# A change to a kernel

A Trainium2 kernel in raw Bass. Each change is traced through the code before it is run; then its result is given, and at the end why.

## The inputs

From the reference program:

~~~python
D_MODEL = 1024
BATCH = 1
SEQ = 256
DEPTH = 1
GRID_W = 64
CTX_LEN = 256
N_MOD = 6
EPS = 1e-6
MLA_HEADS = 4
MLA_Q_RANK = 256
MLA_KV_RANK = 128
MLA_NOPE = 128
MLA_ROPE = 64
MLA_V = 128
MLA_QK = MLA_NOPE + MLA_ROPE
ROPE_AXIS = MLA_ROPE // 2
ROPE_BASE = 10000.0
Q_BLOCK = 128
ML_HEADS = 4
ML_QK = 64
ML_V = 128
ML_CHUNK = 64
CONV_W = 3
FGATE_BIAS_LO = 3.0
FGATE_BIAS_HI = 6.0
MLA_COLS = MLA_Q_RANK + MLA_KV_RANK + MLA_ROPE
ML_COLS = 2 * ML_HEADS * ML_QK + 2 * ML_HEADS * ML_V + 4 * ML_HEADS
IN_COLS = MLA_COLS + ML_COLS
MIX_WIDTH = MLA_HEADS * MLA_V + ML_HEADS * ML_V
PEER_HEADS = 8
N_KEYS = 128
N_EXPERTS = N_KEYS * N_KEYS
PEER_DK = 256
PEER_DKH = PEER_DK // 2
PEER_TOPK = 16
PEER_BLOCK = 128
DEPTH_2 = 2
HEAD_DIM = 64
N_ATTN_HEADS = 8
ATTN_WIDTH = N_ATTN_HEADS * HEAD_DIM
DILATED_PATTERNS = ((128, 1), (512, 4), (2048, 16))
ROPE_THETA = 10000.0
NEG_INF = -1e30
N_DELTA_HEADS = 4
DELTA_DK = 128
DELTA_DV = 128
DELTA_K_WIDTH = N_DELTA_HEADS * DELTA_DK
def setup_inputs(seed=0):
    out = dict(first_inputs(seed))
    for name, value in second_inputs(seed + 1).items():
        if name != "x":
            out[name + "_2"] = value
    return out
def setup_inputs(seed=0):
    import zlib
    import numpy as np
    out = dict(_drawn_inputs(seed))
    spreads = {}
    factors = {'g_norm1': 8.0,
     'g_cq': 8.0,
     'g_ckv': 8.0,
     'g_qn': 8.0,
     'g_kn': 8.0,
     'b_igate': 64.0,
     'g_mlstm': 51.064,
     'g_norm2': 22.992,
     'ffn_conv_b_2': 26.751,
     'dn_norm_w_2': 8.0,
     'norm_pre_mix_2': 4.618,
     'norm_post_mix_2': 7.254,
     'norm_pre_ffn_2': 5.313,
     'norm_post_ffn_2': 7.549}
    for name, (base, spread) in spreads.items():
        noise = np.random.default_rng([zlib.crc32(name.encode()), seed]).standard_normal(out[name].shape)
        drawn = base * np.exp(spread * noise) if base else spread * noise
        out[name] = __import__('jax').numpy.asarray(drawn.astype(out[name].dtype))
    for name, factor in factors.items():
        out[name] = (out[name] * factor).astype(out[name].dtype)
    return out
~~~

## The kernel

This version passes the check below. Parts that the changes do not touch are left out, as marked.

~~~python
from contextlib import ExitStack
import numpy as np
import concourse.bass as bass
from concourse import mybir
F32 = mybir.dt.float32
U32 = mybir.dt.uint32
ALU = mybir.AluOpType
ACT = mybir.ActivationFunctionType
AX = mybir.AxisListType
P = 128
D = 1024
KT = D // P
SEQ, CTX = 256, 256
ALL = SEQ + CTX
EPS = 1e-6
# ... lines 16 to 24 left out
DH = 4
# ... lines 26 to 33 left out
IDENT = 0
# ... lines 35 to 43 left out
BASE = NCONST
# ... lines 45 to 90 left out
def program(nc, a, out):
    with ExitStack() as ctx:
        sems = {}
        def sem(name):
            if name not in sems:
                sems[name] = ctx.enter_context(nc.semaphore(name))
            return sems[name]
        X = ctx.enter_context(nc.sbuf_tensor("residual", [P, 2, D], F32))
        XT = ctx.enter_context(nc.sbuf_tensor("activations_T", [P, KT * ALL], F32))
        RING = ctx.enter_context(nc.sbuf_tensor("weight_ring", [P, WSLOTS, SLOT], F32))
# ... lines 101 to 104 left out
        PS = ctx.enter_context(nc.psum_tensor("psum", [P, 8, 512], F32))
# ... lines 106 to 119 left out
        ident = v(IDENT, P)
# ... lines 121 to 205 left out
        XTP = v(0, KT, SEQ, of=XT)
# ... lines 207 to 212 left out
        Z2 = v(BASE + 5120, 2, 512)
# ... lines 214 to 217 left out
        TQ = v(BASE + 9216, 3, 2, 512)
# ... lines 219 to 221 left out
        TI = v(C0, 8, P)
        TU = v(C0 + 1024, 8, P)
# ... lines 224 to 242 left out
        TB = [v(at_, 3, 4, 2 * P) for at_ in (BASE + 2048, C0 + 8192)]
# ... lines 244 to 246 left out
        ASUM2 = [v(BASE + 3072, 4, P), v(BASE + 3584, 4, P), v(2048, 4, P, of=XT), v(2560, 4, P, of=XT)]
        CVT = [v(at_, 3, 4, 2 * P) for at_ in (BASE + 9216, C0, BASE + 9216)]
        CVB = [v(at_, 2, 2, SEQ) for at_ in (C0 + 6656, C0 + 5120, C0 + 6656)]
        VP1, VP5, VP35, VU2, VU3 = (v(C0 + 11264 + 256 * n, 2, P) for n in range(5))
# ... lines 251 to 263 left out
        SS, MS, RS, HALF, MX, SM, RC, MN = (small(32) for _ in range(8))
# ... lines 265 to 277 left out
        AE, GT, BT, GC, ST1, ST2 = small(4), *(small(2, 4) for _ in range(5))
# ... lines 279 to 334 left out
        for L in range(DEPTH):
# ... lines 336 to 347 left out
        for L in range(DEPTH):
# ... lines 349 to 362 left out
        d_full, d_free, a_full, a_free = sem("d_full"), sem("d_free"), sem("a_full"), sem("a_free")
        block = ctx.enter_context(nc.Block())
        @block.tensor
        def _(pe):
            mm, turn = nc.tensor.matmul, nc.tensor.transpose
            c = {"d": 0, "a": 0, "w": 0}
            def bank_d():
                c["d"] += 1
                if c["d"] > 4:
                    pe.wait_ge(d_free, c["d"] - 4)
                return PS[:, (c["d"] - 1) % 4, :]
            def bank_a():
                c["a"] += 1
                if c["a"] > 4:
                    pe.wait_ge(a_free, c["a"] - 4)
                return PS[:, 4 + (c["a"] - 1) % 4, :]
# ... lines 379 to 383 left out
            def was_read(ring, back=0):
                last_read[ON_PE[c["w"] - 1 - back]] = (ring, c[ring])
# ... lines 386 to 780 left out
            for L in range(DEPTH):
# ... lines 782 to 789 left out
                def row_products(bank, half, tiles, k0, t0, columns, j0, f0):
                    e = slice(half * 256, half * 256 + 256)
                    for k in range(4):
                        ins = mm(bank[:, e], tiles[:, k0 + k, t0:t0 + P], columns[:, j0 + k, f0:f0 + 256], start=k == 0, stop=k == 3)
                    return ins
# ... lines 795 to 822 left out
                def attend():
# ... lines 824 to 832 left out
                    if 1 <= h <= PAIRS:
                        pe.wait_ge(sem("at_p"), PAIRS * L + h)
                        for e in range(2):
                            o = bank_a()
                            for s in range(3):
                                ins = turn(o[:, s * P:(s + 1) * P], ETMP[:, (h - 1) % 2, e, s, :], ident)
                            ins.then_inc(a_full, 1)
                        turned.append(c["a"])
                    if h >= 2:
                        h -= 2
                        pe.wait_ge(a_free, turned[h])
                        o = bank_a()
# ... lines 845 to 852 left out
                t1, t2, t4 = (V2T[:, n, :, :] for n in range(3))
                o = bank_d()
                row_products(o, 0, XTP, 0, 0, w, 0, 0)
                row_products(o, 1, XTP, 4, 0, w, 4, 0).then_inc(d_full, 1)
                m["values"] = c["d"]
# ... lines 858 to 864 stand in the diff
                    for g in range(2):
                        o = bank_a()
                        for q in range(4):
                            f, i = 2 * g + q // 2, q % 2
                            ins = turn(o[:, q * P:(q + 1) * P], QKR[:, wh, i, f * P:(f + 1) * P], ident)
# ... lines 870 to 872 left out
                row_products(o, 0, ASUM2[1], 0, 0, t2, 0, 0)
                row_products(o, 1, ASUM2[2], 0, 0, w, 0, 256).then_inc(d_full, 1)
                o = bank_d()
                row_products(o, 0, XTP, 4, P, t4, 0, 0).then_inc(d_full, 1)
                was_read("d")
                pe.wait_ge(a_free, m["qkt"])
                attend()
                zw = weights(520)
                o = bank_a()
                for k in range(KT):
                    g = 32 * (k % 4)
                    ins = mm(o[g:g + 32, 0:SEQ], zw[:, k, 488:520], XTP[:, k, :], start=k < 4, stop=k >= 4)
                ins.then_inc(a_full, 1)
                m["ba_groups"] = c["a"]
                def rates():
                    pe.wait_ge(sem("four_ready"), 1)
                    pe.wait_ge(a_free, m["ba_groups"])
                    o = bank_a()
# ... lines 891 to 900 left out
                def decays_spread():
                    pe.wait_ge(d_free, m["gc"])
                    for g in range(2):
                        o = bank_d()
                        for q in range(4):
                            h, i = 2 * g + q // 2, q % 2
                            ins = turn(o[:, q * P:(q + 1) * P], GC[:, i, h:h + 1].to_broadcast([P, P]), ident)
                        ins.then_inc(d_full, 1)
                m["tq"] = []
                def columns_turned(wh):
                    pe.wait_ge(sem("cv_silu"), 6 * L + 2 * wh + 2)
                    for i in range(2):
                        o = bank_a()
                        for h in range(DH):
                            ins = turn(o[:, h * P:(h + 1) * P], CV[:, wh * 4 + h, i * P:(i + 1) * P], ident)
                        ins.then_inc(a_full, 1)
                        m["tq"].append(c["a"])
                m["conv"] = []
                for b in range(3):
                    w = weights(512)
                    t1, t2, t4 = (CVT[b][:, n, :, :] for n in range(3))
                    o = bank_d()
                    products(o, 0, 0, 0, w, XTP[:, 0:4, 0:P])
                    products(o, 1, 4, 0, w, XTP[:, 4:8, 0:P]).then_inc(d_full, 1)
                    m["conv"].append(c["d"])
# ... lines 926 to 932 stand in the diff
                    attend()
                    if b == 2:
# ... lines 935 to 962 stand in the diff
                    b, i = next(piece)
                    o = bank_d()
                    for k in range(4):
                        ins = mm(o, MIX2[:, k, i * P:(i + 1) * P], wout[b][:, k, :], start=k == 0, stop=k == 3)
                    ins.then_inc(d_full, 1)
                pe.wait_ge(sem("bt_ready"), L + 1)
                for i in range(2):
                    o = bank_a()
                    for h in range(DH):
                        ins = turn(o[:, h * P:(h + 1) * P], ST2[:, i, h:h + 1].to_broadcast([P, P]), ident)
# ... lines 973 to 977 left out
                def by_keys(F, pieces=((0, 0), (1, 1), (1, 0))):
                    for i, j in pieces:
                        o = bank_d()
                        for h in range(DH):
# ... lines 982 to 985 left out
                pe.wait_ge(sem("t_init"), L + 1)
# ... lines 987 to 996 left out
                def below(lv, half):
                    if lv == 1:
                        pe.wait_ge(sem("am_second"), 2 * L + half + 1)
                    elif lv < 6:
                        pe.wait_ge(sem("am_ready"), 4 * L + lv - 1)
# ... lines 1002 to 1042 left out
                pe.wait_ge(sem("vb_ready"), L + 1)
# ... lines 1044 to 1105 left out
                for b in range(FBLK):
# ... lines 1107 to 1124 left out
                    if b:
                        made = 4 * fast_block(L, b)
                        t1, t2, t4 = (TB[b % 2][:, n, :, :] for n in range(3))
                        o = bank_d()
                        products(o, 0, 0, 0, w, XTP[:, 0:4, 0:P])
                        products(o, 1, 4, 0, w, XTP[:, 4:8, 0:P]).then_inc(d_full, 1)
# ... lines 1131 to 1135 left out
                        products(o, 1, 0, 0, t1, ASUM[0]).then_inc(d_full, 1)
# ... lines 1137 to 1142 left out
                        products(o, 0, 0, 0, t4, XTP[:, 4:8, P:2 * P]).then_inc(d_full, 1)
# ... lines 1144 to 1196 left out
        def _(sp):
# ... lines 1198 to 1203 left out
            def first_load(b):
                for k in range(4):
                    dst, src = first_piece(b, k)
                    sp.dma_start(dst, src).then_inc(sem(f"first_in{b}_{k}"), 16)
# ... lines 1208 to 1211 left out
            sp.dma_start(BROW[:, :], ba[:, 0:2 * D].to_broadcast([2, 2 * D])).then_inc(sem("brow_in"), 16)
# ... lines 1213 to 1215 left out
            sp.dma_start(ident, a["consts"][:, IDENT:IDENT + P]).then_inc(sem("ident_in"), 16)
# ... lines 1217 to 1223 left out
            sp.dma_start(GB[:, :], a["gate_bias"].to_broadcast([P, 16])).then_inc(sem("small_in"), 16)
# ... lines 1225 to 1228 left out
            sp.dma_start(AB2[:, :, :], a["decay"].to_broadcast([P, 16]).rearrange("p (l n) -> p l n", l=DEPTH)).then_inc(sem("small_in"), 16)
# ... lines 1230 to 1232 left out
            for dst, piece in ((MODB[:, 0, :], 2), (MODB[:, 1, :], 3), (MODB[:, 2, :], 4), (MODB[:, 3, :], 5)):
                sp.dma_start(dst, ba[:, piece * D:(piece + 1) * D].to_broadcast([P, D])).then_inc(sem("modb_in"), 16)
# ... lines 1235 to 1248 left out
        def _(pool):
            nc.gpsimd.memset(HALF[:, :], -0.5).then_inc(sem("half"), 1)
            pool.wait_ge(sem("half"), 1)
            norm = iter(range(1, 100))
            def rsqrt(n, lo=0):
                pool.wait_ge(sem("ms_ready"), next(norm))
                nc.gpsimd.tensor_tensor(RS[:, lo:n], MS[:, lo:n], HALF[:, lo:n], ALU.pow).then_inc(sem("rs_ready"), 1)
# ... lines 1256 to 1258 left out
            for lo, hi, name in ((0, QR, "g_cq"), (QR, QR + KVR, "g_ckv"), (384, 576, "g_qn"), (576, 768, "g_kn")):
                pool.dma_start(GAIN[:, lo:hi], a[name].to_broadcast([P, hi - lo])).then_inc(sem("gain_in"), 16)
            pool.dma_start(GOUT[:, :], a["g_mlstm"].to_broadcast([P, 512])).then_inc(sem("gout_in"), 16)
# ... lines 1262 to 1305 left out
            for L in range(DEPTH):
# ... lines 1307 to 1319 left out
                for lv in range(2, 6):
                    if lv == 2:
                        pool.wait_ge(d_free, m["level"][0])
                    if lv > 2:
                        pool.wait_ge(d_full, m["level"][lv - 2])
                    nc.gpsimd.tensor_tensor(AM[:, lv % 2, :, :], AT[:, 0:2, :, :].rearrange("p s h j -> p (s h) j"),
                                            level[:, lv, :].unsqueeze(1).to_broadcast([P, 8, P]), ALU.mult).then_inc(sem("am_ready"), 1)
# ... lines 1327 to 1352 left out
        def _(act):
            af = nc.scalar.activation
            c = {"a": 0}
            def full():
                c["a"] += 1
                act.wait_ge(a_full, c["a"])
                return PS[:, 4 + (c["a"] - 1) % 4, :]
            def squares(jobs):
# ... lines 1361 to 1364 left out
                ins.then_inc(sem("ss_ready"), 1)
# ... lines 1366 to 1370 left out
            ins.then_inc(sem("ss_ready"), 1)
# ... lines 1372 to 1391 left out
            ins.then_inc(sem("ss_ready"), 1)
# ... lines 1393 to 1404 left out
            for f in range(4):
                n = at["ml_qk"][f]
                act.wait_ge(d_full, n)
                act.mul(qkf[f], PS[:, (n - 1) % 4, 0:SEQ if f < 2 else ALL], CONVW[:, f, 1:2]).then_inc(sem("centre_tap"), 1)
# ... lines 1409 to 1454 left out
            def head_squares(i, hp, o):
# ... lines 1456 to 1461 left out
                if hp:
                    act.drain().then_inc(sem("ss_ready"), 1)
# ... lines 1464 to 1501 left out
            for n, (i, hp) in enumerate(BATCHES[:3]):
                exponentials(n)
                mla()
                if n == 2:
# ... lines 1506 to 1510 left out
                    ins.then_inc(sem("ss_ready"), 1)
# ... lines 1512 to 1527 left out
            def output_taken():
                for b in range(2):
                    n = at["out1"] - 1 + b
                    act.wait_ge(d_full, n)
                    act.copy(MIX1[b], PS[:, (n - 1) % 4, :]).then_inc(d_free, 1)
            coming = {4: output_taken, 5: lambda: scores(0, 1), 24: lambda: queries(0, 2), 31: lambda: scores(0, 2),
                      38: lambda: h2_turned(1), 46: lambda: queries(0, 3), 54: lambda: scores(0, 3), 12: lambda: pick_exp(1), 29: lambda: pick_exp(2)}
            def turned(i):
                for h in range(2):
                    o = full()
                    act.copy(XTP[:, 4 * h:4 * h + 4, i * P:(i + 1) * P], o.rearrange("p (k t) -> p k t", k=4)).then_inc(a_free, 1)
            for n in range(2 * PICKS):
# ... lines 1540 to 1577 left out
                act.mul(DIAG[:, j % ND, :], ident, PICKW[:, i, m:m + 1]).then_inc(sem("diag"), 1)
            for L in range(DEPTH):
# ... lines 1580 to 1586 left out
                part = "p (g t) -> p g t"
                act.wait_ge(d_full, m["values"])
                act.copy(VP1, PS[:, (m["values"] - 1) % 4, 0:256].rearrange(part, g=2)).then_inc(sem("cv_copy"), 1)
                act.wait_ge(d_full, m["values"] + 1)
                act.copy(VP5, PS[:, m["values"] % 4, 256:512].rearrange(part, g=2)).then_inc(sem("cv_copy"), 1)
# ... lines 1592 to 1622 left out
                def column_squares(wh):
                    for i in range(2):
                        o = full()
                        for h in range(DH):
                            n = wh * 8 + i * 4 + h
                            act.drain()
# ... lines 1629 to 1635 stand in the diff
                            ins = act.mul(CV[:, n, :], CVB[b][:, f, g, :], CW2[:, L, n, 3:4])
                        ins.then_inc(sem("cv_tap"), 1)
                for b in range(3):
# ... lines 1639 to 1645 stand in the diff
                    if b == 0:
                        o = full()
                        ob = o[:, 0:16].rearrange("p (i n) -> p i n", i=2)
                        act.copy(BT[:, :, :], ob[:, :, 0:4])
                        act.copy(ST1[:, :, :], ob[:, :, 4:8]).then_inc(a_free, 1)
# ... lines 1651 to 1655 left out
                    if b == 1:
                        act.wait_ge(sem("sp_in"), L + 1)
                        af(ST2[:, :, :], ST1[:, :, :], ACT.Abs)
                        af(AE[:, :], AB2[:, L, 0:4], ACT.Exp)
                        af(BT[:, :, :], BT[:, :, :], ACT.Exp, scale=-1.0)
                        act.drain()
                        af(ST2[:, :, :], ST2[:, :, :], ACT.Exp, scale=-1.0).then_inc(sem("sp_exp"), 1)
                        attend()
                        act.wait_ge(sem("sp_plus1"), L + 1)
                        af(ST2[:, :, :], ST2[:, :, :], ACT.Ln).then_inc(sem("sp_ln"), 1)
                        silus(0, 2)
                    if b == 2:
                        column_squares(0)
                silus(2, 4)
                def columns_turned(wh):
# ... lines 1671 to 1692 stand in the diff
                    act.copy(T[:, 4 * half:4 * half + 4, :], o[:, 0:4 * width].rearrange("p (h j) -> p h j", h=4)).then_inc(a_free, 1)
                for half in range(2):
                    heads_of(TW, half, 64)
                for lv in range(1, 6):
                    for half in range(2):
                        heads_of(TU, half, P)
                        if lv < 5:
# ... lines 1700 to 1703 left out
                for i in range(2):
                    o = full()
                    squares([(v(C0 + 3072 + (4 * i + h) * P, P), o[:, h * P:(h + 1) * P], i * 4 + h) for h in range(DH)])
# ... lines 1707 to 1714 left out
                def halves(i, half):
                    for h in range(2):
                        e = slice(h * 512, h * 512 + 512)
                        ins = af(YSQ[:, e], half(h), ACT.Square, accum_out=SS[:, 16 + 2 * i + h:17 + 2 * i + h])
                    ins.then_inc(sem("ss_ready"), 1)
# ... lines 1720 to 1737 left out
                for b in range(FBLK):
                    if b:
                        first = m["fast"][b]
                        act.wait_ge(d_full, first)
                        act.copy(CP1, PS[:, (first - 1) % 4, 0:2 * P].rearrange("p (g t) -> p g t", g=2)).then_inc(sem("fast_copy"), 1)
                        act.wait_ge(d_full, first + 1)
                        act.copy(CP5, PS[:, first % 4, 2 * P:4 * P].rearrange("p (g t) -> p g t", g=2)).then_inc(sem("fast_copy"), 1)
# ... lines 1745 to 1766 left out
                act.copy(CQ1, PS[:, 4 + m["acc"] % 4, :]).then_inc(sem("out_copied"), 1)
                out_squares(0, 0, 1)
                act.wait_ge(sem("acc_full"), 4 * L + 4)
                act.copy(CQ5, PS[:, 4 + (m["acc"] + 3) % 4, :]).then_inc(sem("out_copied"), 1)
                out_squares(0, 1, 2).then_inc(sem("ss_ready"), 1)
# ... lines 1772 to 1778 left out
                out_squares(1, 0, 4).then_inc(sem("ss_ready"), 1)
# ... lines 1780 to 1783 left out
        def _(dve):
            tt, ts, stt, ttr = nc.vector.tensor_tensor, nc.vector.tensor_scalar, nc.vector.scalar_tensor_tensor, nc.vector.tensor_tensor_reduce
            copy = nc.vector.tensor_copy
            c = {"d": 0, "norm": 0}
            def full():
                c["d"] += 1
                dve.wait_ge(d_full, c["d"])
                return PS[:, (c["d"] - 1) % 4, :]
            def mean_of(parts):
                c["norm"] += 1
                dve.wait_ge(sem("ss_ready"), c["norm"])
                for lo, hi, width in parts:
                    ins = ts(MS[:, lo:hi], SS[:, lo:hi], 1.0 / width, EPS, ALU.mult, ALU.add)
                ins.then_inc(sem("ms_ready"), 1)
            def rsqrt_of_mean(parts):
                mean_of(parts)
                dve.wait_ge(sem("rs_ready"), c["norm"])
            def bcast(ap, at_, shape):
                return ap.unsqueeze(at_).to_broadcast(shape)
# ... lines 1803 to 1830 left out
            def tokens_normed(lo, hi):
                rsqrt_of_mean([(lo, hi, D)])
                for n in range(lo, hi):
                    ts(HN[:, n, :], X[:, n, :] if n < 2 else XC[:, n - 2, :], RS[:, n:n + 1], None, ALU.mult).then_inc(sem("hn_ready"), 1)
            def tokens_scaled(which, e, ready):
                for k in range(5):
                    ts(XTv[:, k, e], XTv[:, k, e], MSC[:, k, which:which + 1], MSH[:, k, which:which + 1], ALU.mult, ALU.add).then_inc(sem(ready), 1)
# ... lines 1838 to 1859 left out
            tt(FOUR, FOUR, ident[:, 120:128], ALU.add).then_inc(sem("four_ready"), 1)
# ... lines 1861 to 1884 left out
            tt(LT2[:, :, :], GATE[:, :, 8:16], bcast(GB[:, 8:16], 1, [P, 4, 8]), ALU.add).then_inc(sem("fx_ready"), 1)
# ... lines 1886 to 1901 left out
            dve.wait_ge(sem("rs_ready"), c["norm"])
# ... lines 1903 to 1937 left out
            def mla_probabilities():
                u = next(mla_early, None)
                if u is not None:
# ... lines 1941 to 1943 left out
                    ts(EXPS[:, (u - 1) % 2, :], EXPS[:, (u - 1) % 2, :], RC[:, u - 1:u], None, ALU.mult).then_inc(sem("mla_p"), 1)
            def mla():
                u = next(mla_step)
                if u < 8:
# ... lines 1948 to 1951 left out
                    ts(MX[:, u:u + 1], MN[:, u:u + 1], -float(QK) ** -0.5, None, ALU.mult).then_inc(sem("mla_max"), 1)
# ... lines 1953 to 1958 left out
            ts(LT1[:, :, :], LT1[:, :, :], 1.0, None, ALU.add).then_inc(sem("lf_plus1"), 1)
# ... lines 1960 to 1972 left out
            def gate(i):
                dve.wait_ge(sem("rs_ready"), c["norm"])
# ... lines 1975 to 1981 left out
            def h2_end(i):
                dve.wait_ge(sem("rs_ready"), c["norm"])
                dve.drain()
                for h in range(2):
                    e = slice(h * 512, h * 512 + 512)
                    stt(H2[i][:, e], H2[i][:, e], RS[:, i:i + 1], MODB[:, 1, e], ALU.mult, ALU.add).then_inc(sem("h2_ready"), 1)
# ... lines 1988 to 2006 left out
            def search(k):
# ... lines 2008 to 2042 left out
                tt(gw, BEST[:, 0:n, :], BEST[:, 0:n, 0:1].to_broadcast([P, n, TOPK]), ALU.subtract).then_inc(sem("best_ready"), 1)
            def pick_softmax(k):
# ... lines 2045 to 2052 left out
                tt(gw, gw, bcast(SUM2[:, 0:n], 2, [P, n, TOPK]), ALU.mult).then_inc(sem("g_pick"), 1)
            def pre_norm(i, loads):
# ... lines 2055 to 2058 left out
                ts(HN2[:, i, :], HN2[:, i, :], RS[:, i:i + 1], None, ALU.mult).then_inc(sem("hn2_ready"), 1)
            def post_norm(i, weighted_by_gain):
                c["norm"] += 1
                dve.wait_ge(sem("ss_ready"), c["norm"])
                ts(MS[:, i:i + 1], SS[:, 16 + 2 * i:17 + 2 * i], 1.0 / D, EPS, ALU.mult, ALU.add)
                dve.drain()
                stt(MS[:, i:i + 1], SS[:, 17 + 2 * i:18 + 2 * i], 1.0 / D, MS[:, i:i + 1], ALU.mult, ALU.add).then_inc(sem("ms_ready"), 1)
                weighted_by_gain()
                dve.wait_ge(sem("rs_ready"), c["norm"])
                dve.drain()
                stt(X[:, i, :], MON[:, i, :], RS[:, i:i + 1], X[:, i, :], ALU.mult, ALU.add).then_inc(sem("x_ready"), 1)
# ... lines 2070 to 2080 left out
            def add_row(n):
# ... lines 2082 to 2086 left out
                if n in opened:
                    ts(ACC, row, w, None, ALU.mult).then_inc(sem("v_added"), 1)
# ... lines 2089 to 2098 left out
            for n, (i, hp) in enumerate(BATCHES):
# ... lines 2100 to 2113 left out
                ts(FLO[:, :], FLO[:, :], 88.0, None, ALU.min).then_inc(sem("ml_max"), 1)
# ... lines 2115 to 2144 left out
                if n == 2:
# ... lines 2146 to 2157 left out
                    dve.wait_ge(sem("ss_ready"), c["norm"])
                    ts(MS[:, 0:1], SS[:, 16:17], 1.0 / D, EPS, ALU.mult, ALU.add)
                    dve.drain()
                    stt(MS[:, 0:1], SS[:, 17:18], 1.0 / D, MS[:, 0:1], ALU.mult, ALU.add).then_inc(sem("ms_ready"), 1)
# ... lines 2162 to 2177 left out
            for n in range(2 * PICKS):
# ... lines 2179 to 2213 left out
                if n == AHEAD - 4:
                    dve.wait_ge(sem("rs_ready"), c["norm"])
                    ts(HN2[:, 0, :], HN2[:, 0, :], RS[:, 0:1], None, ALU.mult).then_inc(sem("hn2_ready"), 1)
# ... lines 2217 to 2241 left out
            for L in range(DEPTH):
# ... lines 2243 to 2247 left out
                def quarter_sums(w, t1, t2, t4, done):
                    b11, b12, b21, b22 = (w[:, k:k + 4, f:f + 256] for k in (0, 4) for f in (0, 256))
                    tt(t1, b12, b11, ALU.subtract).then_inc(done, 1)
                    dve.drain()
                    yield
                    tt(b12, b22, b12, ALU.subtract).then_inc(done, 1)
                    tt(t2, b22, t1, ALU.subtract).then_inc(done, 1)
                    dve.drain()
                    yield
                    tt(t4, t2, b21, ALU.subtract).then_inc(done, 1)
# ... lines 2258 to 2267 left out
                def block_of(n, width=512):
                    n = ON_PE[at["mix_w"][L] + n]
                    dve.wait_ge(sem(f"w_in{SLOTS[n]}"), landed[n])
                    return slot8(SLOTS[n], width)
                def conv_weight_sums(b):
                    w = block_of(2 + b)
                    yield from quarter_sums(w, *(CVT[b][:, n, :, :] for n in range(3)), sem("cv_sums"))
                part = "p (g t) -> p g t"
                def first_sums(c11, copied, count):
                    o = full()
                    dve.wait_ge(copied, count + 1)
                    dve.drain()
                    tt(c11, o[:, 2 * P:4 * P].rearrange(part, g=2), VP1, ALU.add).then_inc(d_free, 1)
                    o = full()
                    dve.wait_ge(copied, count + 2)
                    tt(VP35, o[:, 0:2 * P].rearrange(part, g=2), VP5, ALU.add).then_inc(d_free, 1)
                def last_sums(c12, c21, c22, done):
                    o = full()
                    tt(VU2, o[:, 0:2 * P].rearrange(part, g=2), VP1, ALU.add)
                    dve.drain()
                    tt(VU3, o[:, 2 * P:4 * P].rearrange(part, g=2), VU2, ALU.add).then_inc(d_free, 1)
                    tt(c12, VU2, VP35, ALU.add)
                    dve.drain()
                    tt(c22, VU3, VP5, ALU.add)
                    o = full()
                    tt(c21, VU3, o[:, 0:2 * P].rearrange(part, g=2), ALU.subtract).then_inc(d_free, 1)
                    dve.drain().then_inc(done, 1)
                for i in range(2):
                    if i == 1:
                        token_sums(ASUM2, m["mixer_turned"], sem("x_sums"))
                        for _ in quarter_sums(block_of(0), *(V2T[:, n, :, :] for n in range(3)), sem("cv_sums")):
                            pass
                    for wh in range(2):
# ... lines 2301 to 2306 left out
                        tt(q.rearrange("p (h e) -> p h e", h=AH), o.rearrange("p h f e -> p h (f e)"), bcast(rope2[:, 0, i, :], 1, [P, AH, AD]), ALU.mult).then_inc(d_free, 1)
# ... lines 2308 to 2312 left out
                def probabilities():
                    h = next(early, None)
                    if h is not None:
# ... lines 2316 to 2319 left out
                        for e in range(2):
                            for i in range(2):
                                t = ETMP[:, h % 2, e, i:1 + 2 * i, :]
                                ins = ts(t, t, RC[:, n + 2 * e + i:n + 2 * e + i + 1], None, ALU.mult)
                        ins.then_inc(sem("at_p"), 1)
                def attend():
                    h = next(step)
                    if h < PAIRS:
# ... lines 2328 to 2331 left out
                                seg, m = slice(i * P, (1 + 2 * i) * P), n + 2 * e + i
                                ins = ttr(out=ETMP[:, h % 2, e, i:1 + 2 * i, :].rearrange("p s q -> p (s q)"), in0=o[:, seg], in1=v(DILM + i * P, (i + 1) * P),
                                          scale=float(AD) ** -0.5, scalar=-3e38, op0=ALU.add, op1=ALU.max, accum_out=MN[:, m:m + 1])
                            ins.then_inc(d_free, 1)
# ... lines 2336 to 2342 stand in the diff
                    dve.wait_ge(sem("consts_late"), 16)
                attend()
                def convolved_group(g):
                    dve.wait_ge(sem("cv_tap"), 6 * L + g + 1)
# ... lines 2347 to 2351 left out
                            dve.drain()
                    ins.then_inc(sem("cv_done"), 1)
                dve.wait_ge(a_free, m["qkt"])
                weight_sums = conv_weight_sums(1)
# ... lines 2356 to 2362 stand in the diff
                        next(weight_sums)
                        next(weight_sums)
                    else:
                        convolved_group(2 * b - 2)
                    if b == 1:
                        dve.wait_ge(sem("sp_exp"), L + 1)
                        ts(ST2[:, :, :], ST2[:, :, :], 1.0, None, ALU.add).then_inc(sem("sp_plus1"), 1)
                        ts(ST1[:, :, :], ST1[:, :, :], 0.0, None, ALU.max)
                        ts(BT[:, :, :], BT[:, :, :], 1.0, None, ALU.add)
                        dve.drain()
                        nc.vector.reciprocal(BT[:, :, :], BT[:, :, :])
# ... lines 2374 to 2379 left out
                    last_sums(cb[:, :, 1, 0:P], cb[:, :, 0, P:SEQ], cb[:, :, 1, P:SEQ], sem("cv_added"))
                    if b == 0:
# ... lines 2382 to 2384 left out
                        tt(ST1[:, :, :], ST1[:, :, :], bcast(AB2[:, L, 4:8], 1, [P, 2, 4]), ALU.add).then_inc(sem("sp_in"), 1)
                    if b == 1:
                        attend()
                        all_of(conv_weight_sums(2))
                        dve.wait_ge(sem("sp_ln"), L + 1)
# ... lines 2390 to 2400 stand in the diff
                    o = full()
                    copy(MO1[:, i, b * 512:(b + 1) * 512], o).then_inc(d_free, 1)
                for g in range(2):
                    o = full().rearrange("p (h i j) -> p h i j", h=2, i=2)
                    for hh in range(2):
                        h = 2 * g + hh
                        stt(DEC[:, h, 0, :], o[:, hh, 0, :], GC[:, 0, h:h + 1], v(DECM, P), ALU.subtract, ALU.subtract)
                        stt(DEC[:, h, 1, :], o[:, hh, 1, :], GC[:, 1, h:h + 1], v(DECM, P), ALU.subtract, ALU.subtract)
# ... lines 2409 to 2430 stand in the diff
                    o = full()
                    tt(AT[:, seg, :, :], o.rearrange("p (h j) -> p h j", h=4), BROWS[:, (seg + 1) // 2, :, :], ALU.mult).then_inc(d_free, 1)
                dve.drain()
# ... lines 2434 to 2438 left out
                for half in range(2):
                    tt(AM[:, 0, 4 * half:4 * half + 4, :], AT[:, half, :, :], bcast(level[:, 0, :], 1, [P, DH, P]), ALU.mult).then_inc(sem("am_first"), 1)
                for half in range(2):
                    tt(AM[:, 1, 4 * half:4 * half + 4, :], AT[:, half, :, :], bcast(level[:, 1, :], 1, [P, DH, P]), ALU.mult).then_inc(sem("am_second"), 1)
# ... lines 2443 to 2448 stand in the diff
                        z = Z2[:, lv - 3, :].rearrange("p (h e) -> p h e", h=DH)
                        tt(z, z, bcast(DNW[:, L, :], 1, [P, DH, P]), ALU.mult)
                    for half in range(2):
                        s = slice(4 * half, 4 * half + 4)
                        if lv == 0:
                            o = full()
                            tt(TU[:, s, :], TU[:, s, :], AM[:, 0, s, :], ALU.subtract)
                            tt(TI[:, s, :], TI[:, s, :], o.rearrange("p (h j) -> p h j", h=4), ALU.subtract).then_inc(d_free, 1)
                            continue
                        o = full()
                        if lv < 6:
                            for side in SIDES:
                                diagonal = TI[side, s, side]
                                ins = tt(diagonal, diagonal, o[side, 0:256].rearrange("p (h j) -> p h j", h=4), ALU.subtract)
                            ins.then_inc(d_free, 1)
                        else:
                            corner = TU[0:64, s, 64:P]
                            tt(corner, corner, o[0:64, 0:256].rearrange("p (h j) -> p h j", h=4), ALU.subtract).then_inc(d_free, 1)
                    for seg, at_seg in ((0, 0), (1, 2)) if lv == 0 else ((2, 1),) if lv == 1 else ():
                        o = full()
                        tt(QKDT[:, :, at_seg, :], o.rearrange("p (h j) -> p h j", h=4), DEC[:, :, seg, :], ALU.mult).then_inc(d_free, 1)
                    if lv == 2:
                        tt(AT[:, 2, :, :], AT[:, 2, :, :], DEC[:, :, 2, :], ALU.mult)
                        dve.drain().then_inc(sem("qkd_ready"), 1)
                    if 0 < lv < 6:
# ... lines 2474 to 2478 left out
                for e in pairs:
                    o = full()
                    tt(TQ[:, 2, 1, e], TQ[:, 2, 1, e], o[:, 0:2 * P], ALU.subtract).then_inc(d_free, 1)
# ... lines 2482 to 2484 left out
                for i in range(2):
                    n = m["o"][i]
                    c["norm"] += 1
                    dve.wait_ge(sem("ss_ready"), c["norm"])
                    stt(MS[:, 4 * i:4 * i + 4], SS[:, 4 * i:4 * i + 4], 1.0 / P, MS[:, 16 + 4 * i:20 + 4 * i], ALU.mult, ALU.add).then_inc(sem("ms_ready"), 1)
                    dve.wait_ge(sem("rs_ready"), c["norm"])
# ... lines 2491 to 2512 left out
                def column_sums(b):
                    copied = 2 * fast_block(L, b)
                    part = "p (g t) -> p g t"
# ... lines 2516 to 2518 left out
                    tt(CB[:, :, 0, 0:P], o[:, 2 * P:4 * P].rearrange(part, g=2), CP1, ALU.add).then_inc(d_free, 1)
                    o = full()
                    dve.wait_ge(sem("fast_copy"), copied + 2)
                    tt(CP35, o[:, 0:2 * P].rearrange(part, g=2), CP5, ALU.add).then_inc(d_free, 1)
# ... lines 2523 to 2525 left out
                    tt(CU3, o[:, 2 * P:4 * P].rearrange(part, g=2), CU2, ALU.add).then_inc(d_free, 1)
# ... lines 2527 to 2530 left out
                    tt(CB[:, :, 0, P:SEQ], CU3, o[:, 0:2 * P].rearrange(part, g=2), ALU.subtract).then_inc(d_free, 1)
                    dve.drain().then_inc(sem("fast_sums"), 1)
                def weight_sums(b):
                    n = ON_PE[at["ffn_w"][L] + b]
                    w = slot8(SLOTS[n], 512)
                    t1, t2, t4 = (TB[b % 2][:, j, :, :] for j in range(3))
# ... lines 2537 to 2540 left out
                    tt(t1, b12, b11, ALU.subtract).then_inc(sem("w_sums"), 1)
                    dve.drain()
                    tt(b12, b22, b12, ALU.subtract).then_inc(sem("w_sums"), 1)
                    tt(t2, b22, t1, ALU.subtract).then_inc(sem("w_sums"), 1)
                    dve.drain()
                    tt(t4, t2, b21, ALU.subtract).then_inc(sem("w_sums"), 1)
                def out_weight_sums(b):
# ... lines 2548 to 2557 left out
                    tt(t4, t2, b21, ALU.subtract).then_inc(sem("ow_sums"), 1)
# ... lines 2559 to 2616 left out
                tt(COUT[:, 0, 0:512], PS[:, 4 + (m["acc"] + 1) % 4, :], CQ1, ALU.add).then_inc(sem("out_sums"), 1)
# ... lines 2618 to 2670 left out
~~~

## The check

Each version is built for the chip and then run in the instruction-level simulator with its race detector on. The run must end, and the outputs must be finite and agree with the reference within bounds. A version can fail by a data race, a semaphore race, a deadlock, NaN or inf, wrong values, a read of memory that it has not written, or a refusal by the build. The simulator fills memory that was never written with NaN and refuses most reads of bytes that still belong to an earlier tile. The race detector takes semaphore waits and drains, with what follows from them, as order. Queue order serves between TensorE's matmuls and transposes, except in the row-tile case below; on another engine it does not order a compute instruction's write after an earlier compute instruction's read, whatever the distance. It also counts as data races, when nothing orders them, two engines on one PSUM bank and 32-partition quadrant, reads included; two matmuls from different row tiles of one tiling mode into one bank and quadrant; and two Pool instructions in which different Q7 cores both read or both write the same 16 partitions, the cores being counted from each operand's start partition. A wait on an engine's compute instruction covers its earlier compute instructions. Most reads of SBUF or PSUM bytes last written under another tensor's name are refused, padding included.

## Change 1, to the kernel above

~~~diff
--- before.py
+++ after.py
@@ -858,7 +858,7 @@
                 o = bank_d()
                 pe.wait_ge(sem("x_sums"), L + 1)
                 row_products(o, 0, ASUM2[3], 0, 0, w, 4, 256)
-                pe.wait_ge(sem("cv_sums"), 16 * L + 4)
+                pe.wait_ge(sem("cv_sums"), 20 * L + 4)
                 row_products(o, 1, ASUM2[0], 0, 0, t1, 0, 0).then_inc(d_full, 1)
                 for wh in range(2):
                     pe.wait_ge(sem("rot2"), 2 * L + wh + 1)
@@ -926,7 +926,7 @@
                     o = bank_d()
                     pe.wait_ge(sem("x_sums"), L + 1)
                     products(o, 0, 4, 256, w, ASUM2[3])
-                    pe.wait_ge(sem("cv_sums"), 16 * L + 4 * b + 5)
+                    pe.wait_ge(sem("cv_sums"), 20 * L + 4 * b + 5)
                     products(o, 1, 0, 0, t1, ASUM2[0]).then_inc(d_full, 1)
                     if b == 0:
                         rates()
@@ -935,28 +935,36 @@
                         columns_turned(0)
                         decays_summed()
                     o = bank_d()
-                    pe.wait_ge(sem("cv_sums"), 16 * L + 4 * b + 7)
+                    pe.wait_ge(sem("cv_sums"), 20 * L + 4 * b + 7)
                     products(o, 0, 0, 0, t2, ASUM2[1])
                     products(o, 1, 0, 256, w, ASUM2[2]).then_inc(d_full, 1)
                     m["conv"].append(c["d"])
                     o = bank_d()
-                    pe.wait_ge(sem("cv_sums"), 16 * L + 4 * b + 8)
+                    pe.wait_ge(sem("cv_sums"), 20 * L + 4 * b + 8)
                     products(o, 0, 0, 0, t4, XTP[:, 4:8, P:2 * P]).then_inc(d_full, 1)
                     was_read("d")
                     if b < 2:
                         attend()
-                    else:
-                        decays_spread()
-                def z_columns(i):
-                    o = bank_a()
-                    for k in range(KT):
-                        ins = mm(o, XTP[:, k, i * P:(i + 1) * P], zw[:, k, 0:512], start=k == 0, stop=k == KT - 1)
-                    ins.then_inc(a_full, 1)
                 columns_turned(1)
-                z_columns(0)
+                t1, t2, t4 = (CVT[1][:, n, :, :] for n in range(3))
+                o = bank_d()
+                row_products(o, 0, XTP, 0, 0, zw, 0, 0)
+                row_products(o, 1, XTP, 4, 0, zw, 4, 0).then_inc(d_full, 1)
+                m["z"] = c["d"]
+                o = bank_d()
+                row_products(o, 0, ASUM2[3], 0, 0, zw, 4, 256)
+                pe.wait_ge(sem("cv_sums"), 20 * L + 17)
+                row_products(o, 1, ASUM2[0], 0, 0, t1, 0, 0).then_inc(d_full, 1)
+                o = bank_d()
+                pe.wait_ge(sem("cv_sums"), 20 * L + 19)
+                row_products(o, 0, ASUM2[1], 0, 0, t2, 0, 0)
+                row_products(o, 1, ASUM2[2], 0, 0, zw, 0, 256).then_inc(d_full, 1)
+                o = bank_d()
+                pe.wait_ge(sem("cv_sums"), 20 * L + 20)
+                row_products(o, 0, XTP, 4, P, t4, 0, 0).then_inc(d_full, 1)
+                was_read("d", 3)
                 columns_turned(2)
-                z_columns(1)
-                was_read("a", 3)
+                decays_spread()
                 wout = [weights(512), weights(512)]
                 piece = iter([(b, 0) for b in range(2)])
                 def project():
@@ -1629,7 +1637,7 @@
                             ins = af(v(C0 + 3072 + n * P, P), o[:, h * P:(h + 1) * P], ACT.Square, accum_out=SS[:, n:n + 1])
                         ins.then_inc(a_free, 1)
                 def taps(b):
-                    act.wait_ge(sem("cv_added"), 4 * L + b + 2)
+                    act.wait_ge(sem("cv_added"), 5 * L + b + 2)
                     for g in range(2):
                         for f in range(2):
                             n = 4 * b + 2 * g + f
@@ -1639,7 +1647,7 @@
                     n = m["conv"][2 * b]
                     part = "p (g t) -> p g t"
                     act.wait_ge(d_full, n)
-                    act.wait_ge(sem("cv_added"), 4 * L + b + 1)
+                    act.wait_ge(sem("cv_added"), 5 * L + b + 1)
                     act.copy(VP1, PS[:, (n - 1) % 4, 0:2 * P].rearrange(part, g=2)).then_inc(sem("cv_copy"), 1)
                     act.wait_ge(d_full, n + 1)
                     act.copy(VP5, PS[:, n % 4, 2 * P:4 * P].rearrange(part, g=2)).then_inc(sem("cv_copy"), 1)
@@ -1671,22 +1679,26 @@
                     for i in range(2):
                         o = full()
                         act.copy(TQ[:, wh, i, :], o).then_inc(a_free, 1)
-                def z_columns(i):
-                    o = full()
-                    act.copy(Z2[:, i, :], o).then_inc(a_free, 1)
                 taps(2)
                 column_squares(1)
                 act.drain().then_inc(sem("ss_ready"), 1)
+                act.wait_ge(d_full, m["z"])
+                act.wait_ge(sem("cv_added"), 5 * L + 4)
+                act.copy(VP1, PS[:, (m["z"] - 1) % 4, 0:256].rearrange(part, g=2)).then_inc(sem("cv_copy"), 1)
+                act.wait_ge(d_full, m["z"] + 1)
+                act.copy(VP5, PS[:, m["z"] % 4, 256:512].rearrange(part, g=2)).then_inc(sem("cv_copy"), 1)
                 silus(4, 6)
-                z_columns(0)
+                act.wait_ge(d_full, m["z"] + 3)
+                for T in (TI, TU):
+                    ins = act.copy(T[:, :, :], ident.unsqueeze(1).to_broadcast([P, 8, P]))
+                ins.then_inc(sem("t_init"), 1)
                 columns_turned(2)
                 act.wait_ge(sem("dec_in"), L + 1)
                 af(DEC[:, :, :, :], DEC[:, :, :, :], ACT.Exp).then_inc(sem("dec_exp"), 1)
-                z_columns(1)
                 for i in range(2):
                     o = full()
                     act.copy(BROWS[:, i, :, :], o.rearrange("p (h j) -> p h j", h=4)).then_inc(a_free, 1)
-                act.drain()
+                act.wait_ge(sem("cv_added"), 5 * L + 5)
                 af(Z2[:, :, :], Z2[:, :, :], ACT.Silu).then_inc(sem("z_silu"), 1)
                 def heads_of(T, half, width):
                     o = full()
@@ -2336,7 +2348,7 @@
                         dve.drain()
                         ts(MX[:, n:n + 4], MN[:, n:n + 4], -1.0, None, ALU.mult).then_inc(sem("at_max"), 1)
                 v2 = [[V2[:, i, h * 256:(h + 1) * 256].rearrange(part, g=2) for h in range(2)] for i in range(2)]
-                first_sums(v2[0][0], sem("cv_copy"), 8 * L)
+                first_sums(v2[0][0], sem("cv_copy"), 10 * L)
                 all_of(conv_weight_sums(0))
                 last_sums(v2[0][1], v2[1][0], v2[1][1], sem("cv_added"))
                 if L == 0:
@@ -2356,7 +2368,7 @@
                 for b in range(3):
                     cb = CVB[b]
                     probabilities()
-                    first_sums(cb[:, :, 0, 0:P], sem("cv_copy"), 8 * L + 2 * b + 2)
+                    first_sums(cb[:, :, 0, 0:P], sem("cv_copy"), 10 * L + 2 * b + 2)
                     if b < 2:
                         attend()
                     if b == 0:
@@ -2390,11 +2402,23 @@
                         tt(ST1[:, :, :], ST1[:, :, :], ST2[:, :, :], ALU.add)
                         dve.drain()
                         stt(GT[:, :, :], ST1[:, :, :], -1.0, bcast(AE[:, :], 1, [P, 2, 4]), ALU.mult, ALU.mult).then_inc(sem("g_ready"), 1)
-                for T in (TI, TU):
-                    ins = copy(T[:, :, :], bcast(ident, 1, [P, 8, P]))
-                ins.then_inc(sem("t_init"), 1)
+                for _ in quarter_sums(block_of(1, 520), *(CVT[1][:, n, :, :] for n in range(3)), sem("cv_sums")):
+                    pass
                 for g in (4, 5):
                     convolved_group(g)
+                z2 = [[Z2[:, i, h * 256:(h + 1) * 256].rearrange(part, g=2) for h in range(2)] for i in range(2)]
+                first_sums(z2[0][0], sem("cv_copy"), 10 * L + 8)
+                c["norm"] += 1
+                dve.wait_ge(sem("ss_ready"), c["norm"])
+                ts(MS[:, 0:16], SS[:, 0:16], EPS, None, ALU.add).then_inc(sem("ms_ready"), 1)
+                dve.drain()
+                ts(MS[:, 16:24], MS[:, 0:8], EPS * P, None, ALU.mult)
+                last_sums(z2[0][1], z2[1][0], z2[1][1], sem("cv_added"))
+                key_rates = RS[:, 8:16].rearrange("p (i h) -> p i h", i=2)
+                dve.wait_ge(sem("rs_ready"), c["norm"])
+                tt(ST1[:, :, :], BT[:, :, :], key_rates, ALU.mult)
+                dve.drain()
+                tt(ST2[:, :, :], ST1[:, :, :], key_rates, ALU.mult).then_inc(sem("bt_ready"), 1)
                 share = iter([(b, 0) for b in range(2)])
                 def projected():
                     b, i = next(share)
@@ -2409,22 +2433,6 @@
                         ins = ts(DEC[:, h, 2, :], o[:, hh, 1, :], GC[:, 0, h:h + 1], None, ALU.subtract)
                     ins.then_inc(d_free, 1)
                 dve.drain().then_inc(sem("dec_in"), 1)
-                c["norm"] += 1
-                dve.wait_ge(sem("ss_ready"), c["norm"])
-                ts(MS[:, 0:16], SS[:, 0:16], EPS, None, ALU.add).then_inc(sem("ms_ready"), 1)
-                dve.drain()
-                ts(MS[:, 16:24], MS[:, 0:8], EPS * P, None, ALU.mult)
-                key_rates = RS[:, 8:16].rearrange("p (i h) -> p i h", i=2)
-                dve.wait_ge(sem("rs_ready"), c["norm"])
-                tt(ST1[:, :, :], BT[:, :, :], key_rates, ALU.mult)
-                dve.drain()
-                tt(ST2[:, :, :], ST1[:, :, :], key_rates, ALU.mult).then_inc(sem("bt_ready"), 1)
-                dve.wait_ge(a_free, m["tq"][5])
-                for i in range(2):
-                    for h in range(DH):
-                        e = TQ[:, 2, i, h * P:(h + 1) * P]
-                        ins = ts(e, e, ST1[:, i, h:h + 1], None, ALU.mult)
-                ins.then_inc(sem("vb_ready"), 1)
                 projected()
                 dve.wait_ge(a_free, m["brows"])
                 for seg in range(3):
@@ -2443,6 +2451,15 @@
                 projected()
                 dve.drain()
                 for lv in range(7):
+                    if lv == 0:
+                        dve.wait_ge(sem("t_init"), L + 1)
+                    if lv == 5:
+                        dve.wait_ge(a_free, m["tq"][5])
+                        for i in range(2):
+                            for h in range(DH):
+                                e = TQ[:, 2, i, h * P:(h + 1) * P]
+                                ins = ts(e, e, ST1[:, i, h:h + 1], None, ALU.mult)
+                        ins.then_inc(sem("vb_ready"), 1)
                     if lv in (3, 4):
                         dve.wait_ge(sem("dnw_in"), 16)
                         dve.wait_ge(sem("z_silu"), L + 1)
~~~

### Trace

1. Hunks in order.
- PE, values: the `cv_sums` base goes from 16L to 20L.
- PE, conv and z: same base. `decays_spread` moves behind `columns_turned(2)`. z becomes four d banks made from `CVT[1]`, `ASUM2` and `zw`. The release becomes `was_read("d", 3)`.
- ACT `taps` and the VP copies: `cv_added` base 5L.
- ACT: z copies into VP1 and VP5, TI/TU initialised here, and the drain before the Silu replaced by `cv_added` 5L+5.
- DVE: `cv_copy` base 10L. `quarter_sums` on block 1, then z `first_sums`/`last_sums` into Z2. The norm and ST1/ST2 block moves ahead of DEC. The v scaling moves to lv 5, and lv 0 gains a `t_init` wait.

2. Semaphore totals per layer.
- `quarter_sums` increments four times (t1, b12, t2, t4). It runs for values, b=0, 1, 2 and z, so 20. For z the values are 20L+17 (t1), +18 (b12), +19 (t2), +20 (t4). PE waits 17 before t1, 19 before t2 and the changed b12, and 20 before t4. For b=2 the waits are 13, 15 and 16, which match.
- `cv_copy`: 2+6+2 = 10. z passes count 10L+8, so it waits for 9 and 10.
- `cv_added`: v2, three conv blocks and z make 5. `taps(2)` waits 5L+4 and the Silu 5L+5. All bases agree for L=0 and L=1.

3. Is the z algebra that of the values block? Bank 1 holds XTP(0)·b11 and XTP(4)·b21. Bank 2 holds ASUM2[3]·b22 and ASUM2[0]·t1. Bank 3 holds ASUM2[1]·t2 and ASUM2[2]·b12. Bank 4 holds XTP(4, P)·t4. The values lines have the same operands and offsets, and `z2` is sliced exactly as `v2`. The result is finite and the same product.

4. Does DVE change `zw` under a reader? b12 is k 0..3, columns 256:512. The beta/decay matmuls read `zw[:, k, 488:520]`, which overlaps columns 488:512. They precede every conv bank on PE, and DVE has passed `full()` for b=2, whose `d_full` increment comes from a later PE matmul. Matmuls complete in program order, as the Trainium skill's TensorE page says, so those reads are finished. z bank 1 reads only b11 and b21 and bank 2 reads b22, which `quarter_sums` never writes. No race here.

5. Right slot and right release? `block_of(1, 520)` is the block after values, and PE takes values, zw, conv 0, 1, 2. With `back=3`, `c["w"]-1-3` names zw. The recorded ring count is z bank 4, whose matmuls waited for `cv_sums` 20, itself behind the DVE reads and the DVE `w_in` wait. The SP lines using `last_read` are left out.

6. `CVT[1]` occupies C0..C0+3072. Its b=1 PE readers finished before b=2's banks reached DVE. TI is C0..C0+1024 and TU is C0+1024..C0+2048, so ACT's new copies overwrite t1 and part of t2. Could PE still be reading them? ACT waits `d_full` at `m["z"] + 3`. With m["z"] = n, the four banks are n..n+3, so that wait covers the t4 matmuls and all before them; PE's `cv_sums` 20 covers DVE's own reads. ACT's square scratch spans C0+3072..C0+5120 and does not touch TI or TU.

7. Readers of TI/TU: PE keeps `t_init`. DVE formerly wrote them itself and now has `dve.wait_ge(sem("t_init"), L + 1)` at lv 0, before `tt(TU...)`. ACT's later `heads_of(TU, ...)` follows a PE bank that came after PE's `t_init` wait.

8. VP1/VP5 reuse: ACT waits `cv_added` 5L+4. That increment is on the drain after b=2's `last_sums`, the last reader of both. At the next layer ACT has already passed 5L+5. DVE's VP35 and VU2 rewrites come after that same drain, and the RAW cases have drains inside `first_sums` and `last_sums`.

9. PSUM conflict: ACT reads 0:256 of bank n while DVE wants 256:512. DVE waits `copied, count + 1` first, and count+2 for bank n+1. PE rewrites a bank only after DVE's `d_free`, which follows the copy. ACT's index `m["z"] % 4` is bank n+1. Ordered.

10. Z2 (BASE+5120..BASE+6144) is now written by DVE, earlier than ACT wrote it. Earlier PE and ACT accesses are behind DVE's waits on z's `d_full` and on ACT's z `cv_copy`; earlier DVE accesses are behind the drain in `first_sums`. The Silu waits 5L+5, on the closing drain, so the removed ACT drain protected nothing that remains. Whether hidden names share `ASUM2`'s bytes cannot be read. Of the visible writers, DEC comes after the z banks on DVE.

11. Moved norm block: it still consumes the next `c["norm"]`, and ACT increments `ss_ready` before it waits for z. Does ST1 or ST2 get written over an open read? Their previous DVE reads (the ST1 sum and GT) are followed by drains in `quarter_sums` and `first_sums`. ACT's use ended at `sp_ln`. Pool's RS write waits on `ms_ready`, covering older DVE reads. key_rates still waits `rs_ready`. A drain separates ST1 from ST2.

12. v scaling: `dve.wait_ge(a_free, m["tq"][5])` moved with it; indices 4 and 5 are wh=2. TQ[:, 2] is BASE+11264..BASE+12288, the t4 part of `CVT[2]`; PE turned wh=2 after reading it, so ACT's copy is ordered. The later DVE subtraction on TQ takes a PE bank after `vb_ready`. Might PE want `vb_ready` before a level that DVE must finish first? PE's wait stands after `below` and 41 left-out lines, so its exact place between levels is not visible; only a position before lv 4's products would block.

13. Deadlock walk.
- PE: `columns_turned(1)` needs silus(2,4), which ACT issues before `taps(2)`. The z banks need b=2's frees and DVE's sums, both ahead of DVE's z waits.
- ACT: squares, then VP copies, then silus(4,6). Those need convolved groups 4 and 5, which DVE runs before `first_sums(z2...)` and which need only `taps(2)`.
- PE then turns wh=2 and spreads the decays, after z frees.
- DVE finishes z, the norm and `bt_ready`, then DEC, `dec_in`, and waits for BROWS. ACT's bank order is now wh=1, wh=2, BROWS, equal to PE's; both z a-banks went on both sides. The d order is z, decays, project on both sides. No cycle.

14. Legality: ACT copying a broadcast `ident` to fp32 SBUF is ordinary. `row_products` gives 256 fp32 columns inside one bank, and the second half's start comes after the first half is complete. `part` and `T` are defined where used.

15. The riskiest new access is ACT's TI/TU overwrite of `CVT[1]`, closed by `act.wait_ge(d_full, m["z"] + 3)`. What stays open is only unseen: the SP lines using `last_read`, the place of PE's `vb_ready` wait and hidden aliases of `ASUM2`. The printed lines show no fault, so the forecast is that the check is passed.

Verdict before the run: it passes the check (chance of passing: 83 in 100).

### Result

The version passed the check. It also gave the right result on a Trainium2 chip.

## Why change 1 passed

A near version failed with a data race:

~~~text
RaceCondition: Single-core race (core 0)
WRITE(weight_ring) without proper synchronization with prior op READ(weight_ring) which is DVE instruction #1506, but this WRITE is only synchronized with DVE instructions through #1505. The current op is SDMA packets on HWDGE queue of SP (qSPDynamicHW) engines 0,1,2,3,4,5,6,7,8,9,10,11,12,13,14,15 (#67 on engine 0).
Prior Instruction I-13318 : DVE TensorTensor out=[dt.float32@arena_set+17168:[[28248, 128], [1, 1024]]] in=[dt.float32@arena_set+16144:[[28248, 128], [1, 1024]], dt.float32@weight_ring_set+10400:[[16640, 128], [520, 4], [1, 256]]] op=AluOpType.subtract  update:S[cv_sums]++1
[cut]
~~~

From that version to this one:

~~~diff
--- before.py
+++ after.py
@@ -960,8 +960,8 @@
                 row_products(o, 0, ASUM2[1], 0, 0, t2, 0, 0)
                 row_products(o, 1, ASUM2[2], 0, 0, zw, 0, 256).then_inc(d_full, 1)
-                was_read("d", 3)
                 o = bank_d()
                 pe.wait_ge(sem("cv_sums"), 20 * L + 20)
                 row_products(o, 0, XTP, 4, P, t4, 0, 0).then_inc(d_full, 1)
+                was_read("d", 3)
                 columns_turned(2)
                 decays_spread()
~~~

The slot of `zw` is read by two engines. PE's last read of it is `row_products(o, 1, ASUM2[2], 0, 0, zw, 0, 256)` in z bank 3. DVE still reads it in `tt(t4, t2, b21, ALU.subtract)`, the fourth `cv_sums` increment of the z block, 20L+20. Bank 3 waits only for 20L+19, so its completion says nothing about that read.

`was_read("d", 3)` now stands after bank 4. Bank 4 does not touch `zw`, but it follows `pe.wait_ge(sem("cv_sums"), 20 * L + 20)`, so its recorded count carries DVE's last read as well.

The near version recorded bank 3's count. The message fits: DVE #1506 subtracts a ring operand from an arena operand and writes 1024 elements above it, which is t4 from t2. The ring step of 520 is the width of `zw`. Offset 10400 is 8320 + 4 × 520, so it is k 4, columns 0: b21. The refill was ordered only through #1505.

SP's wait is left out. That stop at #1505 makes a wait on `d_full` likely, since z's `d_free` increments come after all of `quarter_sums`. The rule is from the code and the message: a refill must be ordered after every engine's last read.

The trace in hindsight. Step 5 decided it: bank 4's matmuls "waited for `cv_sums` 20, itself behind the DVE reads". That is the order the near version lacks, though step 15 ranked another access as riskiest.

One step has false words. Step 6 says the copies overwrite "t1 and part of t2". Each sum takes 4 × 256 = 1024 elements, so t2 is C0+1024..C0+2048, exactly TU: all of t2 is overwritten. The `d_full` wait it cites still covers that.

Steps 5, 10 and 12 left the SP wait, aliases of `ASUM2` and the place of PE's `vb_ready` wait to unseen lines. The pass settles that none of them fails in the simulator; the chip run gave the right result.

To carry over. When a ring slot is released by a count recorded on one engine, check that the recorded point also follows the last read by every other engine, even if that means releasing after an instruction that does not use the slot.
